# A change to a kernel

A Trainium2 kernel in raw Bass. Each change is traced through the code before it is run; then its result is given, and at the end why.

## The inputs

From the reference program:

~~~python
D_MODEL = 1024
BATCH = 1
SEQ = 256
DEPTH = 2
GRID_W = 64
CTX_LEN = 256
D_CONV = 512
CONV_K = 31
D_SSD = 512
SSD_HEADDIM = 64
SSD_HEADS = D_SSD // SSD_HEADDIM
SSD_GROUPS = 2
SSD_STATE = 128
SSD_CONV_K = 5
SSD_CHUNK = 128
D_BC = SSD_GROUPS * SSD_STATE
D_XBC = D_SSD + 2 * D_BC
D_MIX = D_CONV + D_SSD
D_IN = 2 * D_CONV + D_SSD + D_XBC + 2 * SSD_HEADS
MOE_GROUPS = 4
MOE_PER_GROUP = 4
N_EXPERTS = MOE_GROUPS * MOE_PER_GROUP
MOE_TOPK = 2
EXPERT_FF = 256
RMS_EPS = 1e-6
LN_EPS = 1e-5
DEPTH_2 = 4
CHUNK = 64
N_MIXERS = 3
EPS = 1e-6
N_FOX = (DEPTH_2 + 2) // 3
N_S5 = (DEPTH_2 + 1) // 3
N_POOL = DEPTH_2 // 3
FOX_HEADS = 16
FOX_HEAD_DIM = D_MODEL // FOX_HEADS
Q_BLOCK = 128
FOX_IN = 3 * D_MODEL + FOX_HEADS
FORGET_BIAS_CENTER = 3.0
S5_GROUP = 16
S5_GROUPS = D_MODEL // S5_GROUP
S5_STATE = 64
S5_DT_MIN = 1e-3
S5_DT_MAX = 1e-1
POOL_WINDOWS = (2, 4, 8, 16)
POOL_GROUPS = len(POOL_WINDOWS)
POOL_WIDTH = D_MODEL // POOL_GROUPS
F32 = jnp.float32
def setup_inputs(seed=0):
    out = dict(first_inputs(seed))
    for name, value in second_inputs(seed + 1).items():
        if name != "x":
            out[name + "_2"] = value
    return out
def setup_inputs(seed=0):
    import zlib
    import numpy as np
    out = dict(_drawn_inputs(seed))
    spreads = {}
    factors = {'g_mix': 3.019,
     'conv_ln_g': 5.606,
     'conv_ln_b': 5.427,
     'ssd_conv_b': 7.797,
     'd_skip': 64.0,
     'ssd_norm_g': 8.363,
     'b_router_group': 39.857,
     'b_router_expert': 27.828,
     's5_a_re_2': 64.0,
     's5_b_re_2': 2.92,
     's5_b_im_2': 2.849,
     's5_c_re_2': 2.9,
     's5_c_im_2': 2.858,
     'pool_b_2': 8.0,
     'g_ffn': 4.906,
     'conv_b': 2.727}
    for name, (base, spread) in spreads.items():
        noise = np.random.default_rng([zlib.crc32(name.encode()), seed]).standard_normal(out[name].shape)
        drawn = base * np.exp(spread * noise) if base else spread * noise
        out[name] = jnp.asarray(drawn.astype(out[name].dtype))
    for name, factor in factors.items():
        out[name] = (out[name] * factor).astype(out[name].dtype)
    return out
~~~

## The kernel

This version passes the check below. Parts that the changes do not touch are left out, as marked.

~~~python
import math
from contextlib import ExitStack
import numpy as np
import concourse.bass as bass
import concourse.mybir as mybir
ALU = mybir.AluOpType
ACT = mybir.ActivationFunctionType
AX = mybir.AxisListType
F32 = mybir.dt.float32
BF16 = mybir.dt.bfloat16
F32R = mybir.dt.float32r
I32 = mybir.dt.int32
P = 128
D = 1024
KC = D // P
T = 256
TB = T // P
GRID_W = 64
ROWS = T // GRID_W
DEPTH = 2
TAPS = 31
HALF = TAPS // 2
STAPS = 5
HEADS = 8
HD = 64
EXPERTS = 16
# ... lines 27 to 32 stand in the diff
S5_LEVELS = 8
BATCH = 4
POOLS = 4
RING = 4
HIGH = 2
TCOLS = 2 * P
TILE = KC * TCOLS
# ... lines 40 to 59 left out
for _n, _s in VEC_SHAPES:
    VEC_AT[_n] = (_at, _s)
# ... lines 62 to 68 stand in the diff
    CON_AT[_n] = (_at, _s)
    _at += int(np.prod(_s))
NCON = _at
def const_arrays():
    i = np.arange(P)
    up = (i[:, None] <= i[None, :]).astype(np.float32)
    lo = (i[:, None] >= i[None, :]).astype(np.float32)
    one = np.ones((P, P), np.float32)
    c = {
        "ident": np.eye(P, dtype=np.float32),
# ... lines 79 to 84 stand in the diff
    }
    con = np.concatenate([c[n].reshape(P, -1) for n, _ in CONSTS], 1).astype(np.float32)
# ... lines 87 to 89 left out
    return con, masks.astype(mybir.dt.np(BF16)), np.ascontiguousarray(pool)
ADA_TILES = 6 * D // TCOLS
# ... lines 92 to 98 stand in the diff
        plan += [(("win", l), WIN_TILES, WIN_TILES * l)]
# ... lines 100 to 106 stand in the diff
        elif i == 1:
            plan += [(("s5in", i), HALF_D, 0), (("glu", i), 2 * HALF_D, 0)]
# ... lines 109 to 113 left out
TILE_AT, SPLIT_AT, DOWN_AT = {}, {}, {}
SPLIT, SHARED, DOWNS = [], [], 0
_at = 0
for _n, _k, _ in PLAN:
    TILE_AT[_n], SPLIT_AT[_n] = _at, len(SPLIT)
    for _i in range(_k):
# ... lines 120 to 126 stand in the diff
def shared(c):
    return SHARED[c] > (SHARED[c - 1] if c else 0)
def program(nc, dram, out, known):
    ctx = ExitStack()
    seen, count, sems = {}, {}, {}
    def sem(name):
        if name not in sems:
            sems[name] = ctx.enter_context(nc.semaphore(name))
            count[name] = 0
        return sems[name]
    def done(name, key=None, by=1):
        s = sem(name)
        count[name] += by
        seen[name, key] = count[name]
        return s, by
    def at(name, key=None):
        return sem(name), known.get((name, key), 1)
    def loop_base(name, key, total):
        sem(name)
        seen[name, key] = count[name]
        count[name] += total
        return seen[name, key]
    def base(name, key):
        sem(name)
        return known.get((name, key), 0)
    with ctx:
        def sb(name, shape, dt=F32):
            return ctx.enter_context(nc.sbuf_tensor(name, [P] + list(shape), dt))
# ... lines 155 to 159 left out
        high = [sb(f"high{i}", [TILE]) for i in range(HIGH)]
        dring, dring_r = zip(*(shared_sb(f"dring{i}", [D]) for i in range(RING)))
        dhigh = [sb(f"dhigh{i}", [D]) for i in range(HIGH)]
# ... lines 163 to 166 left out
        HT, HT_r = shared_sb("HT", [KC, 2 * T])
        MIX, MIX_r = shared_sb("MIX", [KC, 2 * T])
        wide = sb("wide", [4160])
        border, border_r = shared_sb("border", [3176])
        zs_b = sb("zs_b", [4 * 2 * T])
        ssdb, ssdb_r = shared_sb("ssdb", [KC * 2 * T])
        sig = sb("sig", [2, 2 * T])
# ... lines 174 to 180 left out
        aneg = sb("aneg", [2, 16])
        nacum = sb("nacum", [TB, 16])
# ... lines 183 to 189 stand in the diff
            o, s = VEC_AT[name]
            x = vec[:, o:o + int(np.prod(s))]
            return x if len(s) == 1 else x.rearrange("p (a b) -> p a b", a=s[0])
        def k(name):
            o, s = CON_AT[name]
            return con[:, o:o + int(np.prod(s))]
        identb, mask_f, mask_b, zeros = msk[:, 0:P], msk[:, P:2 * P], msk[:, 2 * P:3 * P], msk[:, 3 * P:]
        ident = k("ident")
        def view(buf, off, *shape):
            x = buf[:, off:off + int(np.prod(shape))]
            names = "abcd"[:len(shape)]
            if len(shape) == 1:
                return x
            return x.rearrange(f"p ({' '.join(names)}) -> p {' '.join(names)}",
                               **dict(zip(names[:-1], shape[:-1])))
# ... lines 205 to 211 left out
        dec_f0, dec_f1 = view(wide, 0, 2, T), view(wide, 512, 2, P)
        dec_b1, dec_b0 = view(wide, 768, 2, T), view(wide, 1280, 2, P)
# ... lines 214 to 220 stand in the diff
        xtok, btok = view(ssdb, 0, TB, 512), view(ssdb, 1024, TB, 2, P)
# ... lines 222 to 246 left out
        counts = view(border, 0, POOLS, T)
# ... lines 248 to 253 stand in the diff
            nc.tensor.wait_ge(sem("low_pool"), c + 1 + RING * g)
            return r(high[c % HIGH][:]), r(ring_r[SPLIT[c] % RING][:])
        def make_low(eng, engine, c, g=0):
            if engine == "dve" and not shared(c):
                return
            cut = TILE // 2 if shared(c) else 0
            at_ = slice(0, cut) if engine == "dve" else slice(cut, TILE)
            w, h = ring[SPLIT[c] % RING][:, at_], high[c % HIGH][:, at_]
            eng.wait_ge(sem("high"), c + 1 + RING * g)
            low = r(ring_r[SPLIT[c] % RING][:, at_])
            eng.tensor_tensor(low, w, h, ALU.subtract).then_inc(sem(f"low_{engine}"), 1)
        def make_down_low(eng, engine, d, g=0):
            at_ = slice(0, D // 2) if engine == "dve" else slice(D // 2, D)
            w, h = dring[d % RING][:, at_], dhigh[d % HIGH][:, at_]
            eng.wait_ge(sem("down_high"), d + 1 + RING * g)
            low = r(dring_r[d % RING][:, at_])
            eng.tensor_tensor(low, w, h, ALU.subtract).then_inc(sem(f"down_low_{engine}"), 1)
        def slices_loop(eng, slices, one, apart=0):
# ... lines 272 to 274 left out
            with eng.Fori(apart, turns) as g:
                for j in range(RING):
# ... lines 277 to 282 stand in the diff
                if t >= RING:
                    sp.wait_ge(sem("tile_free"), t - RING + 1 + RING * g)
                sp.dma_start(ring[t % RING][:], src).then_inc(sem(f"tile_loaded{t % RING}"), 16)
            def load_down(d, src, g=0):
# ... lines 287 to 293 stand in the diff
                    d0 = DOWN_AT[name]
# ... lines 295 to 315 left out
        def _(pool):
# ... lines 317 to 322 left out
            def swiglu(name, slices):
                c0, d0 = SPLIT_AT[name], DOWN_AT[name]
                def one(j, g):
                    if c0 + j + 2 < len(SPLIT):
                        make_low(pool, "pool", c0 + j + 2, g)
                    if j + 1 < slices:
# ... lines 329 to 334 stand in the diff
                for n in range(S5_LEVELS):
# ... lines 336 to 348 left out
            def clear_wide(key, after):
                pool.wait_ge(*after)
                nc.gpsimd.memset(wide[:], 0.0).then_inc(*done("wide_zero", key))
            nc.gpsimd.memset(border[:], 0.0).then_inc(*done("border_zero", 0))
            make_low(pool, "pool", 0)
            make_low(pool, "pool", 1)
# ... lines 355 to 362 stand in the diff
            tiles(("foxin", 0))
# ... lines 364 to 370 left out
            tiles(("foxout", 0))
            swiglu(("ffn", 0), FFN_SLICES)
            pool.wait_ge(*at("x_ready", (("ffn", 0), KC - 1)))
            pool.dma_start(bblk, dram["s5_b"]).then_inc(*done("s5_loaded", 0, 16))
            pool.dma_start(cT, dram["s5_c"]).then_inc(*done("s5_loaded", 1, 16))
            tiles(("s5in", 1))
# ... lines 377 to 380 left out
            tiles(("glu", 1))
# ... lines 382 to 386 left out
            tiles(("foxin", 3))
            tiles(("foxout", 3))
            swiglu(("ffn", 3), FFN_SLICES)
        mm = nc.tensor.matmul
        @block.tensor
        def _(pe):
            def mm3(o, a, b, first, last, **kw):
                mm(o, a[0], b[0], start=first, stop=last and bool(kw), **kw)
                mm(o, a[0], b[1], start=False, stop=last and bool(kw), **kw)
                return mm(o, a[1], b[0], start=False, stop=last, **kw)
# ... lines 397 to 412 left out
                    i.then_inc(sem("tile_free"), 1)
# ... lines 414 to 539 left out
            def wout(l, tok):
                groups = [(lambda bank: bank[:, 0:tok.stop], by_column(HT_r, MIX_r, tok, j % 2)) for j in range(KC)]
                project(("wout", l), groups, [0, 1, 2, 3], lambda c: at("mixed", (l, c)),
                        lambda j: at("res_dve", (("wout", l), j)))
            def router(l, blocks):
# ... lines 545 to 564 stand in the diff
                for c in range(KC):
                    pe.wait_ge(*ready(c))
                def gate_up(j, g):
                    wh, wl = low_ready(c0 + j, g)
                    for m in range(2):
                        for c in range(KC):
                            a = slice(c * TCOLS + m * P, c * TCOLS + m * P + P)
                            i = mm3(ps[4 + j % 2][:, m * T:m * T + T], (wh[:, a], wl[:, a]), (r(xh(c)), r(xl(c))),
                                    c == 0, c == KC - 1)
                    i.then_inc(sem("tile_free"), 1)
                def down(j, g):
                    d = d0 + j
                    pe.wait_ge(sem("down_low_dve"), d + 1 + RING * g)
                    pe.wait_ge(sem("down_low_pool"), d + 1 + RING * g)
                    pe.wait_ge(sem("hidden"), hid0 + j + 1 + RING * g)
                    dh, dl = r(dhigh[d % HIGH][:]), r(dring_r[d % RING][:])
# ... lines 581 to 584 left out
                    i.then_inc(sem("down_free"), 1)
# ... lines 586 to 716 left out
                nc.tensor.sem_inc(sem("tile_free"), 1)
# ... lines 718 to 720 left out
            pe.wait_ge(sem("vec_loaded"), 16 * 2)
            for l in range(DEPTH):
                both, last = slice(0, 2 * T), l == DEPTH - 1
# ... lines 724 to 736 left out
                mean4(("ssd_ms", l), lambda c: sq[:, 4 + c, tok], 6, tok, lambda c: at("ssd_sq", l))
# ... lines 738 to 747 stand in the diff
                mean_square(name, slice(0, T))
# ... lines 749 to 758 left out
        act_fn = nc.scalar.activation
        @block.scalar
        def _(act):
# ... lines 762 to 769 left out
            def make_high(c, g=0):
                if c >= len(SPLIT):
                    return
                t = SPLIT[c]
                act.wait_ge(sem(f"tile_loaded{t % RING}"), 16 * (t // RING + 1) + 16 * g)
                if c >= HIGH:
                    act.wait_ge(sem("tile_free"), SPLIT[c - HIGH] + 1 + RING * g)
                nc.scalar.copy(r(high[c % HIGH][:]), ring[t % RING][:]).then_inc(sem("high"), 1)
            def make_down_high(d, g=0):
                act.wait_ge(sem(f"down_loaded{d % RING}"), 16 * (d // RING + 1) + 16 * g)
                if d >= HIGH or not isinstance(g, int):
                    act.wait_ge(sem("down_free"), d - HIGH + 1 + RING * g)
                nc.scalar.copy(r(dhigh[d % HIGH][:]), dring[d % RING][:]).then_inc(sem("down_high"), 1)
            def ada(l):
                for j in range(ADA_TILES):
                    act.wait_ge(sem("tile_free"), TILE_AT["ada", l] + j + 1)
# ... lines 786 to 789 left out
                        act.wait_ge(sem("vec_loaded"), 32)
# ... lines 791 to 881 left out
            def mixer_norms(l, tok):
# ... lines 883 to 887 left out
                act_fn(rms[:, tok], ps[7][:, tok], ACT.Sqrt, bias=k("eps5")).then_inc(*done("ln_root", l))
                act.wait_ge(*at("mean4", ("ssd_ms", l)))
                act.wait_ge(*at("ln_rstd", l))
                act_fn(rms[:, tok], ps[6][:, tok], ACT.Sqrt, bias=k("eps6")).then_inc(*done("ssd_root", l))
# ... lines 892 to 896 left out
                for c in range(KC):
                    if c >= 4:
                        act.wait_ge(*at("ssd_out", (l, c - 4)))
                    nc.scalar.copy(r(HT_r[:, c, tok]), MIX[:, c, tok]).then_inc(*done("mix_high", (l, c)))
            def router(l):
# ... lines 902 to 912 stand in the diff
                def one(j, g):
                    act.wait_ge(sem("tile_free"), t0 + j + 1 + RING * g)
                    act_fn(gact[:, j % 2, :], ps[4 + j % 2][:, 0:T], ACT.Silu).then_inc(sem("gate_act"), 1)
                    make_high(c0 + j + 2, g)
                    if j + 1 < slices:
                        make_down_high(d0 + j + 1, g)
# ... lines 919 to 923 left out
            def fox(i_layer):
                for j in range(24):
                    act.wait_ge(*proj_at(("foxin", i_layer), j))
                    bank = ps[j % 4]
# ... lines 928 to 934 left out
                    tiles_after(("foxin", i_layer), j)
# ... lines 936 to 961 left out
                    tiles_after(("s5in", 1), j)
# ... lines 963 to 976 left out
                    tiles_after(("glu", 1), 2 * j + 1)
# ... lines 978 to 980 left out
            act.wait_ge(sem("x_loaded"), 16)
            act.wait_ge(sem("con_loaded"), 16)
            act.wait_ge(sem("vec_loaded"), 32)
            for l in range(DEPTH):
# ... lines 985 to 988 left out
                squares(("mix", l), slice(0, 2 * T),
                        (lambda c: at("x_ready", (("moe", l - 1, 1), c))) if l else lambda c: (sem("x_loaded"), 16))
# ... lines 991 to 1001 left out
                for a in range(HALF_D):
                    tiles_after(("wout", l), 2 * a + 1)
# ... lines 1004 to 1012 stand in the diff
                squares(name, slice(0, T), lambda c: at("x_ready", (("ffn", i_layer - 1), c) if i_layer else ("first", c)))
# ... lines 1014 to 1026 left out
        stt, tt, ts = nc.vector.scalar_tensor_tensor, nc.vector.tensor_tensor, nc.vector.tensor_scalar
        tss = nc.vector.tensor_single_scalar
        @block.vector
        def _(dve):
            dve.wait_ge(sem("con_loaded"), 16)
            dve.wait_ge(sem("vec_loaded"), 32)
            dve.wait_ge(sem("x_loaded"), 16)
# ... lines 1034 to 1244 left out
            def router(l, n):
# ... lines 1246 to 1266 left out
                tt(rt[:, 1, 0:n, 4:8], a(2), mx.to_broadcast([P, n, 4]), ALU.subtract).then_inc(*done("rt_shift", l))
                first_max(a(4), a(5), a(2), mx, n)
                stt(a(6), a(4), -BIG, a(2), ALU.mult, ALU.add)
                dve.drain()
# ... lines 1271 to 1276 stand in the diff
                tt(a(10), rt[:, 2, 0:n, 4:8], a(7), ALU.mult)
# ... lines 1278 to 1282 left out
                dve.drain()
# ... lines 1284 to 1307 stand in the diff
                    if c0 + j + 2 < len(SPLIT):
# ... lines 1309 to 1311 left out
                    dve.drain()
# ... lines 1313 to 1323 stand in the diff
            def fox(i_layer):
                j_fox = i_layer // 3
                tiles(("foxin", i_layer))
# ... lines 1327 to 1407 left out
                tiles(("s5in", 1))
# ... lines 1409 to 1457 left out
                    tiles(("glu", 1), j)
# ... lines 1459 to 1491 left out
            for l in range(DEPTH):
# ... lines 1493 to 1509 left out
                dve.drain()
# ... lines 1511 to 1518 stand in the diff
            dve.drain()
            for c in range(KC):
                stt(XT2[:, c, :], XT2[:, c, :], v("g_final")[:, c:c + 1], rstd[:, 0:T], ALU.mult, ALU.mult)\
                    .then_inc(*done("x_ready", ("first", c)))
            dve.drain()
            for i_layer in range(4):
# ... lines 1525 to 1530 left out
                else:
# ... lines 1532 to 1538 stand in the diff
    return seen
def win_taken(l, j):
    ch = W_IN_ORDER[j]
    return ("gated", (l, ch)) if ch < 4 else ("win_act", (l, j))
def lay_out(a):
# ... lines 1544 to 1552 left out
    def slices(w, n):
        return [cols(w[:, TCOLS * i:TCOLS * i + TCOLS]) for i in range(n)]
    def gate_up(g, u, j):
        return cols(np.concatenate([g[:, P * j:P * j + P], u[:, P * j:P * j + P]], 1))
# ... lines 1557 to 1622 left out
    dram = {n: nc.dram_tensor(f"in_{n}", x.shape, mybir.dt.from_np(x.dtype), kind="ExternalInput").ap()
            for n, x in arrays.items()}
# ... lines 1625 to 1636 left out
~~~

## The check

Each version is built for the chip and then run in the instruction-level simulator with its race detector on. The run must end, and the outputs must be finite and agree with the reference within bounds. A version can fail by a data race, a semaphore race, a deadlock, NaN or inf, wrong values, a read of memory that it has not written, or a refusal by the build. The simulator fills memory that was never written with NaN and refuses most reads of bytes that still belong to an earlier tile.

## Change 1, to the kernel above

~~~diff
--- before.py
+++ after.py
@@ -27,6 +27,9 @@
 FF = P
 EXPERT_FF = 256
 SLICES = EXPERTS * EXPERT_FF // FF
+PER_BLOCK = EXPERT_FF // FF
+OVER = 8
+OVER_SLICES = OVER * PER_BLOCK
 FFN_SLICES = 2816 // FF
 FOX_HEADS = 16
 S5_CH = 32
@@ -62,7 +65,8 @@
     _at += int(np.prod(_s))
 NVEC = _at
 CONSTS = ([("ident", (P,)), ("fw4", (4, P)), ("bw4", (4, P)), ("mean1024", (P,)), ("mean512", (P,)),
-           ("first4", (4,)), ("eps6", (1,)), ("eps5", (1,)), ("halfpi", (1,))])
+           ("first4", (4,)), ("first_row", (EXPERTS,)), ("over_row", (EXPERTS,)), ("expert_id", (EXPERTS,)),
+           ("block_id", (OVER,)), ("eps6", (1,)), ("eps5", (1,)), ("halfpi", (1,))])
 CON_AT = {}
 _at = 0
 for _n, _s in CONSTS:
@@ -79,6 +83,10 @@
         "fw4": np.concatenate([up, up, one, one], 1),
         "bw4": np.concatenate([one, one, lo, lo], 1),
         "mean1024": one / D, "mean512": one / (D // 2),
+        "first_row": np.broadcast_to(np.arange(EXPERTS, dtype=np.float32) * P - 1, (P, EXPERTS)),
+        "over_row": np.broadcast_to((EXPERTS - 1 - np.arange(EXPERTS, dtype=np.float32)) * P, (P, EXPERTS)),
+        "expert_id": np.broadcast_to(np.arange(EXPERTS, dtype=np.float32), (P, EXPERTS)),
+        "block_id": np.broadcast_to(np.arange(OVER, dtype=np.float32), (P, OVER)),
         "first4": np.broadcast_to(np.arange(4, 0, -1, dtype=np.float32), (P, 4)),
         "eps6": np.full((P, 1), 1e-6, np.float32), "eps5": np.full((P, 1), 1e-5, np.float32),
         "halfpi": np.full((P, 1), math.pi / 2, np.float32),
@@ -92,7 +100,7 @@
 WIN_TILES = len(W_IN_ORDER) // 2
 HALF_D = D // TCOLS
 RAW = ("ada", "poolw")
-WITH_DVE = ("moe", "ffn", "foxin", "foxout", "s5in", "glu")
+WITH_DVE = ("moe", "over", "ffn", "foxin", "foxout", "s5in", "glu")
 def tile_plan():
     plan = [(("ada", 0), ADA_TILES, 0)]
     for l in range(DEPTH):
@@ -100,7 +108,7 @@
         if l + 1 < DEPTH:
             plan += [(("ada", l + 1), ADA_TILES, ADA_TILES * (l + 1))]
         plan += [(("wout", l), HALF_D, HALF_D * l)]
-        plan += [(("moe", l, s), SLICES, SLICES * l) for s in (range(2) if l == 0 else range(1))]
+        plan += [(("moe", l), SLICES, SLICES * l), (("over", l), OVER_SLICES, SLICES * l)]
     for i in range(4):
         if i in (0, 3):
             plan += [(("foxin", i), 3 * HALF_D, 3 * HALF_D * (i // 3)), (("foxout", i), HALF_D, HALF_D * (i // 3))]
@@ -120,7 +128,7 @@
         if _n[0] not in RAW:
             SPLIT.append(_at + _i)
             SHARED.append((SHARED[-1] if SHARED else 0) + (_n[0] in WITH_DVE))
-    if _n[0] in ("moe", "ffn"):
+    if _n[0] in ("moe", "over", "ffn"):
         DOWN_AT[_n] = DOWNS
         DOWNS += _k
     _at += _k
@@ -183,7 +191,6 @@
         wst = sb("wst", [2, TB, 16])
         rt = sb("rt", [4, 4, 20])
         rs1 = sb("rs1", [16, 4, 4])
-        comb = sb("comb", [4, 16])
         s5p = sb("s5p", [20, S5_CH])
         ps = [ctx.enter_context(nc.psum_tensor(f"bank{b}", [P, 512], F32)) for b in range(8)]
         def v(name):
@@ -214,7 +221,20 @@
         off_f, off_b = view(wide, 1536, 2, T), view(wide, 2048, 2, T)
         mix0, mix1 = view(wide, 2560, 2, T), view(wide, 3072, 2, T)
         part0, part1 = view(wide, 3584, 2, P), view(wide, 3840, 2, P)
-        cw = view(wide, 0, EXPERTS, T)
+        htok, ytok = view(wide, 0, 2 * TB, D), view(wide, 0, 2, 2, D)
+        xrows, yrows = view(zs_b, 0, 2, D), view(ssdb, 0, 2, D)
+        xT = HT_r[:].rearrange("p a b -> p (a b)").rearrange("p (q h c t) -> p q h c t", q=2, h=2, c=KC)
+        hrows = view(border, 1536, 2, P)
+        sigf = sig[:].rearrange("p a b -> p (a b)")
+        pick, picked, row = view(sigf, 0, 2, 4, EXPERTS), view(sigf, 128, 4, EXPERTS), view(sigf, 192, 4, EXPERTS)
+        past, extra, prod = view(sigf, 256, 4, EXPERTS), view(sigf, 320, 4, EXPERTS), view(sigf, 384, 2, 4, EXPERTS)
+        slot_f, weight = view(sigf, 512, 2, 4), view(sigf, 520, 2, 4)
+        in_block, below = view(sigf, 528, OVER, EXPERTS), view(sigf, 656, OVER, EXPERTS)
+        over_f = view(sigf, 784, OVER)
+        slot, over_expert = view(sigf, 792, 2, 4).bitcast(I32), view(sigf, 800, OVER).bitcast(I32)
+        overflow = view(sigf, 808, 1).bitcast(I32)
+        x_slots = nc.dram_tensor("x_slots", ((EXPERTS + OVER) * P, D), F32, kind="Internal").ap()
+        y_slots = nc.dram_tensor("y_slots", ((EXPERTS + OVER) * P, D), F32, kind="Internal").ap()
         hid = view(border_r, 0, 2, 2, T)
         gact = view(border, 1024, 2, T)
         hraw = view(border, 1536, T)
@@ -248,6 +268,8 @@
         def proj_at(name, j):
             return at("proj", (name, j)) if j % 2 == 0 else (sem("tile_free"), TILE_AT[name] + j // 2 + 1)
         block = ctx.enter_context(nc.Block())
+        def sum_at(c, stream=0):
+            return ps[c // 2 if stream == 0 else 7 - c // 2], (c % 2) * T
         def low_ready(c, g=0):
             if shared(c):
                 nc.tensor.wait_ge(sem("low_dve"), SHARED[c] + RING * g)
@@ -277,6 +299,15 @@
                     one(j, g)
             for j in range(turns * RING, slices):
                 one(j, 0)
+        def rows_loaded(name, b):
+            return sem(f"x_loaded{b % 2}_{name[0]}{name[1]}")
+        def if_overflow(eng, l, run, else_):
+            eng.wait_ge(*at("overflow", l))
+            blocks_ = eng.value_load(overflow[0:1, 0:1], min_val=0, max_val=OVER)
+            with eng.If(blocks_ > 0):
+                run()
+            with eng.Else():
+                else_()
         @block.sync
         def _(sp):
             def load(t, src, g=0):
@@ -287,7 +318,33 @@
                 if d >= RING:
                     sp.wait_ge(sem("down_free"), d - RING + 1 + RING * g)
                 sp.dma_start(dring[d % RING][:], src).then_inc(sem(f"down_loaded{d % RING}"), 16)
+            def over(name, first):
+                t0, d0, l = TILE_AT[name], DOWN_AT[name], name[1]
+                def run():
+                    for b in range(OVER):
+                        e = sp.value_load(over_expert[0:1, b:b + 1], min_val=0, max_val=EXPERTS - 1)
+                        for i in range(PER_BLOCK):
+                            j = PER_BLOCK * b + i
+                            load(t0 + j, dram["moe"][bass.ds(first + i + PER_BLOCK * e, 1)].rearrange("a p c -> p (a c)"))
+                            load_down(d0 + j, dram["moe_down"][bass.ds(first + i + PER_BLOCK * e, 1)].rearrange("a p c -> p (a c)"))
+                def skip():
+                    for i in range(RING):
+                        sp.wait_ge(sem(f"tile_loaded{i}"), 16 * ((t0 - i + RING - 1) // RING))
+                        sp.sem_inc(sem(f"tile_loaded{i}"), 16 * OVER_SLICES // RING)
+                        sp.wait_ge(sem(f"down_loaded{i}"), 16 * ((d0 - i + RING - 1) // RING))
+                        sp.sem_inc(sem(f"down_loaded{i}"), 16 * OVER_SLICES // RING)
+                if_overflow(sp, l, run, skip)
             for name, n, first in PLAN:
+                if name[0] == "over":
+                    over(name, first)
+                    continue
+                if name == ("wout", 0):
+                    sp.wait_ge(sem("vec_loaded"), 32)
+                    none = zeros.bitcast(F32).unsqueeze(1).to_broadcast([P, 4, D // 4])
+                    for slots_, b0 in ((x_slots, 0), (y_slots, EXPERTS)):
+                        rows = slots_.rearrange("(b p) (q c) -> p b q c", p=P, q=4)
+                        for b in range(b0, EXPERTS + OVER):
+                            sp.dma_start(rows[:, b], none).then_inc(sem("slots_cleared"), 16)
                 t0, src = TILE_AT[name], dram[name[0]]
                 if name in DOWN_AT:
                     downs = dram[name[0] + "_down"]
@@ -329,6 +386,57 @@
                         make_down_low(pool, "pool", d0 + j + 1, g)
                 make_down_low(pool, "pool", d0)
                 slices_loop(pool, slices, one)
+            def scatter(l, blocks):
+                pool.wait_ge(sem("slots_cleared"), 16 * (EXPERTS + 2 * OVER))
+                pool.wait_ge(*at("slots", l))
+                for b in range(blocks):
+                    pool.wait_ge(*at("h_tok", (l, b)))
+                    for i in range(2):
+                        pool.indirect_dma_start(x_slots, bass.IndirectOffsetOnAxis(slot[:, i, b:b + 1], 0), htok[:, b, :], None)\
+                            .then_inc(*done("x_scattered", (l, b, i), 16))
+                pool.wait_ge(*at("x_scattered", (l, blocks - 1, 1)))
+            def experts(name, blocks, row0):
+                c0, d0, slices, turned0 = SPLIT_AT[name], DOWN_AT[name], PER_BLOCK * blocks, base("x_turned", name)
+                def rows(b, g):
+                    src = x_slots[bass.ds(row0 + P * b + 2 * P * g, P)] if not isinstance(g, int) else \
+                        x_slots[row0 + P * b:row0 + P * b + P]
+                    pool.dma_start(xrows[:, b % 2, :], src).then_inc(rows_loaded(name, b), 16)
+                def one(j, g):
+                    if j + 2 < slices:
+                        make_low(pool, "pool", c0 + j + 2, g)
+                    if j + 1 < slices:
+                        make_down_low(pool, "pool", d0 + j + 1, g)
+                    if j % 2 == 0 and j // 2 + 2 < blocks:
+                        pool.wait_ge(sem("x_turned"), turned0 + j // 2 + 1 + RING // 2 * g)
+                        rows(j // 2 + 2, g)
+                if turned0:
+                    pool.wait_ge(sem("x_turned"), turned0)
+                for b in range(2):
+                    rows(b, 0)
+                if name[0] == "over":
+                    for a in range(2):
+                        make_low(pool, "pool", c0 + a)
+                make_down_low(pool, "pool", d0)
+                slices_loop(pool, slices, one)
+            def moe(l, blocks):
+                scatter(l, blocks)
+                experts(("moe", l), EXPERTS, 0)
+                name = ("over", l)
+                def skip():
+                    pool.drain()
+                    pool.sem_inc(sem("low_pool"), OVER_SLICES)
+                    pool.sem_inc(sem("down_low_pool"), OVER_SLICES)
+                if_overflow(pool, l, lambda: experts(name, OVER, EXPERTS * P), skip)
+                for a in range(2):
+                    make_low(pool, "pool", SPLIT_AT[name] + OVER_SLICES + a)
+                for p in range(2):
+                    pool.wait_ge(sem(f"y_stored{p}"), base(f"y_stored{p}", name) + 16 * OVER // 2)
+                for b in range(blocks):
+                    if b >= 2:
+                        pool.wait_ge(*at("y_turned", (l, b - 2)))
+                    for i in range(2):
+                        pool.indirect_dma_start(ytok[:, b % 2, i, :], None, y_slots, bass.IndirectOffsetOnAxis(slot[:, i, b:b + 1], 0))\
+                            .then_inc(*done("y_tok", (l, b, i), 16))
             def rotations(b, batch):
                 tab = table[b]
                 ptt = nc.gpsimd.tensor_tensor
@@ -355,8 +463,7 @@
             for l in range(DEPTH):
                 tiles(("win", l), lambda: clear_wide(l, at("mean_square", ("mix", l))))
                 tiles(("wout", l))
-                for s in range(2 if l == 0 else 1):
-                    swiglu(("moe", l, s), SLICES)
+                moe(l, 2 * TB if l == 0 else TB)
                 if l == 0:
                     pool.wait_ge(*at("x_ready", (("moe", 0, 1), KC - 1)))
                     nc.gpsimd.memset(border[:], 0.0).then_inc(*done("border_zero", 1))
@@ -545,20 +652,96 @@
                 for c in range(KC):
                     pe.wait_ge(*at("normed", (("ffn", l), c)))
                 small_rows(6, 0, 20, v(f"w_rt{l}"), MIX_r, HT_r, blocks).then_inc(*done("logits", l))
-            def comb_rows(l, s):
-                pe.wait_ge(*at("comb", l))
-                for j in range(EXPERTS // 2):
-                    if j >= 2:
-                        pe.wait_ge(*at("cw_sb", (l, s, j - 2)))
-                    for e in range(2):
-                        for b in range(TB):
-                            at_e = comb[:, 2 * s + b, 2 * j + e:2 * j + e + 1]
-                            i = mm(ps[6 + j % 2][:, e * T + b * P:e * T + b * P + P],
-                                   at_e.to_broadcast([P, P]), ident, start=True, stop=True)
-                    i.then_inc(*done("cw", (l, s, j)))
+            def tokens(l, blocks):
+                for b in range(blocks):
+                    if b >= 2:
+                        pe.wait_ge(*at("h_tok", (l, b - 2)))
+                    t = slice(b * P, b * P + P)
+                    for c in range(KC):
+                        o = ps[2 * (b % 2) + c // 4][:, (c % 4) * P:(c % 4) * P + P]
+                        mm(o, MIX_r[:, c, t], ident, start=True, stop=False)
+                        i = mm(o, HT_r[:, c, t], ident, start=False, stop=True)
+                    i.then_inc(*done("h_turned", (l, b)))
+                fw = k("fw4")
+                up, one = fw[:, 0:P], fw[:, 2 * P:3 * P]
+                pe.wait_ge(*at("picks", l))
+                for b in range(blocks):
+                    o = ps[6][:, 128 + EXPERTS * b:128 + EXPERTS * b + EXPERTS]
+                    for b2 in range(b + 1):
+                        mm(o, up if b2 == b else one, picked[:, b2, :], start=b2 == 0, stop=b2 == b)
+                for b in range(blocks):
+                    i = mm(ps[6][:, 256:256 + EXPERTS], one, picked[:, b, :], start=b == 0, stop=b == blocks - 1)
+                i.then_inc(*done("ranks", l))
+            def experts(name, blocks):
+                c0, d0, slices = SPLIT_AT[name], DOWN_AT[name], PER_BLOCK * blocks
+                split0, raw0, hid0, taken0 = (base(x, name) for x in ("x_split", "hid_raw", "hidden", "out_taken"))
+                loop_base("x_turned", name, blocks)
+                loop_base("hid_turned", name, slices)
+                def turn_rows(b, g):
+                    pe.wait_ge(rows_loaded(name, b), 16 * (b // 2 + 1) + 16 * g)
+                    if split0 or b or not isinstance(g, int):
+                        pe.wait_ge(sem("x_split"), split0 + b + RING // 2 * g)
+                    for c in range(KC):
+                        i = nc.tensor.transpose(ps[6 + c // 4][:, (c % 4) * P:(c % 4) * P + P],
+                                                xrows[:, b % 2, c * P:c * P + P], ident)
+                    i.then_inc(sem("x_turned"), 1)
+                def gate_up(j, g, half):
+                    b = j // 2
+                    wh, wl = low_ready(c0 + j, g)
+                    pe.wait_ge(sem("x_split"), split0 + b + 1 + RING // 2 * g)
+                    for c in range(half * KC // 2, (half + 1) * KC // 2):
+                        a = slice(c * TCOLS, c * TCOLS + TCOLS)
+                        i = mm3(ps[4 + j % 2][:, 0:TCOLS], (r(xT[:, b % 2, 0, c, :]), r(xT[:, b % 2, 1, c, :])),
+                                (wh[:, a], wl[:, a]), c == 0, c == KC - 1)
+                    if half:
+                        i.then_inc(sem("tile_free"), 1)
+                def turn_hidden(j, g):
+                    pe.wait_ge(sem("hid_raw"), raw0 + j + 1 + RING * g)
+                    nc.tensor.transpose(ps[4 + j % 2][:, TCOLS:TCOLS + P], hrows[:, j % 2, :], ident).then_inc(sem("hid_turned"), 1)
+                def down(j, g):
+                    d, b = d0 + j, j // 2
+                    if j % 2 == 0 and (taken0 or b >= 2 or not isinstance(g, int)):
+                        pe.wait_ge(sem("out_taken"), taken0 + b - 1 + RING // 2 * g)
+                    pe.wait_ge(sem("down_low_dve"), d + 1 + RING * g)
+                    pe.wait_ge(sem("down_low_pool"), d + 1 + RING * g)
+                    pe.wait_ge(sem("hidden"), hid0 + j + 1 + RING * g)
+                    dh, dl = r(dhigh[d % HIGH][:]), r(dring_r[d % RING][:])
+                    h = (r(hid[:, j % 2, 0, 0:P]), r(hid[:, j % 2, 1, 0:P]))
+                    for n in range(2):
+                        a = slice(n * D // 2, (n + 1) * D // 2)
+                        i = mm3(ps[2 * (b % 2) + n][:], h, (dh[:, a], dl[:, a]), j % 2 == 0, j % 2 == 1)
+                    i.then_inc(sem("down_free"), 1)
+                def one(j, g):
+                    if j % 2 == 0 and j // 2 + 1 < blocks:
+                        turn_rows(j // 2 + 1, g)
+                    if j + 1 < slices:
+                        gate_up(j + 1, g, 0)
+                    turn_hidden(j, g)
+                    if j + 1 < slices:
+                        gate_up(j + 1, g, 1)
+                    down(j, g)
+                turn_rows(0, 0)
+                gate_up(0, 0, 0)
+                gate_up(0, 0, 1)
+                slices_loop(pe, slices, one, 0 if taken0 else 1)
+            def moe(l, blocks):
+                tokens(l, blocks)
+                experts(("moe", l), EXPERTS)
+                def skip():
+                    pe.drain()
+                    for name, n in (("tile_free", OVER_SLICES), ("down_free", OVER_SLICES), ("x_turned", OVER),
+                                    ("hid_turned", OVER_SLICES)):
+                        pe.sem_inc(sem(name), n)
+                if_overflow(pe, l, lambda: experts(("over", l), OVER), skip)
+                pe.wait_ge(sem("out_taken"), base("out_taken", ("over", l)) + OVER)
+                for b in range(blocks):
+                    pe.wait_ge(*at("y_sum", (l, b)))
+                    for c in range(KC):
+                        bank, col = sum_at(c, b // TB)
+                        i = nc.tensor.transpose(bank[:, col + (b % TB) * P:col + (b % TB) * P + P],
+                                                ytok[:, b % 2, 0, c * P:c * P + P], ident)
+                    i.then_inc(*done("y_turned", (l, b)))
             def swiglu(name, slices, xh, xl, ready):
-                if name == ("moe", 0, 1):
-                    pe.wait_ge(*at("x_ready", (("moe", 0, 0), KC - 1)))
                 c0, d0, hid0 = SPLIT_AT[name], DOWN_AT[name], base("hidden", name)
                 for b in range(4):
                     mm(ps[b][:], zeros[:, 0:P], zeros, start=True, stop=True)
@@ -738,10 +921,7 @@
                 wout(l, tok)
                 mean_square(("ffn", l), tok)
                 router(l, 2 if last else 4)
-                for s in range(1 if last else 2):
-                    comb_rows(l, s)
-                    swiglu(("moe", l, s), SLICES, lambda c, s=s: MIX_r[:, c, s * T:s * T + T],
-                           lambda c, s=s: HT_r[:, c, s * T:s * T + T], lambda c: at("cw_sb", (l, s, EXPERTS // 2 - 1)))
+                moe(l, TB if last else 2 * TB)
             mean_square(("final1",), slice(0, T))
             for i_layer in range(4):
                 name = (("fox", 0), ("s5",), ("pool",), ("fox", 3))[i_layer]
@@ -902,11 +1082,68 @@
                 act.wait_ge(*at("rt_shift", l))
                 act_fn(rt[:, 2, :, 0:4], rt[:, 1, :, 0:4], ACT.Exp)
                 act_fn(rt[:, 2, :, 4:8], rt[:, 1, :, 4:8], ACT.Exp).then_inc(*done("rt_exp", l))
-            def comb_rows(l, s):
-                for j in range(EXPERTS // 2):
-                    act.wait_ge(*at("cw", (l, s, j)))
-                    nc.scalar.copy(cw[:, 2 * j:2 * j + 2, :].rearrange("p a b -> p (a b)"), ps[6 + j % 2][:])\
-                        .then_inc(*done("cw_sb", (l, s, j)))
+            def experts(name, blocks, row0):
+                t0, c0, d0, slices = TILE_AT[name], SPLIT_AT[name], DOWN_AT[name], PER_BLOCK * blocks
+                turned0, hid_turned0 = base("x_turned", name), base("hid_turned", name)
+                taken0 = loop_base("out_taken", name, blocks)
+                stored0 = [loop_base(f"y_stored{p}", name, 16 * blocks // 2) for p in range(2)]
+                loop_base("gate_act", name, slices)
+                loop_base("x_high", name, blocks)
+                loop_base("hid_high", name, slices)
+                def split_rows(b, g):
+                    act.wait_ge(sem("x_turned"), turned0 + b + 1 + RING // 2 * g)
+                    for n in range(2):
+                        i = nc.scalar.copy(r(xT[:, b % 2, 0, 4 * n:4 * n + 4, :].rearrange("p a b -> p (a b)")), ps[6 + n][:])
+                    i.then_inc(sem("x_high"), 1)
+                def store(b, g):
+                    act.wait_ge(sem("down_free"), d0 + 2 * b + 2 + RING * g)
+                    if stored0[b % 2] or b >= 2 or not isinstance(g, int):
+                        act.wait_ge(sem(f"y_stored{b % 2}"), stored0[b % 2] + 16 * (b // 2) + 16 * g)
+                    for n in range(2):
+                        i = nc.scalar.copy(yrows[:, b % 2, n * D // 2:(n + 1) * D // 2], ps[2 * (b % 2) + n][:])
+                    i.then_inc(sem("out_taken"), 1)
+                    act.wait_ge(sem("out_taken"), taken0 + b + 1 + RING // 2 * g)
+                    dst = y_slots[row0 + P * b:row0 + P * b + P] if isinstance(g, int) else \
+                        y_slots[bass.ds(row0 + P * b + 2 * P * g, P)]
+                    act.dma_start(dst, yrows[:, b % 2, :]).then_inc(sem(f"y_stored{b % 2}"), 16)
+                def one(j, g):
+                    act.wait_ge(sem("tile_free"), t0 + j + 1 + RING * g)
+                    act_fn(gact[:, j % 2, 0:P], ps[4 + j % 2][:, 0:P], ACT.Silu).then_inc(sem("gate_act"), 1)
+                    if j + 2 < slices:
+                        make_high(c0 + j + 2, g)
+                    act.wait_ge(sem("hid_turned"), hid_turned0 + j + 1 + RING * g)
+                    nc.scalar.copy(r(hid[:, j % 2, 0, 0:P]), ps[4 + j % 2][:, TCOLS:TCOLS + P]).then_inc(sem("hid_high"), 1)
+                    if j % 2 == 0 and j // 2 + 1 < blocks:
+                        split_rows(j // 2 + 1, g)
+                    if j + 1 < slices:
+                        make_down_high(d0 + j + 1, g)
+                    if j % 2:
+                        store(j // 2, g)
+                if name[0] == "over":
+                    for a in range(2):
+                        make_high(c0 + a)
+                make_down_high(d0)
+                split_rows(0, 0)
+                slices_loop(act, slices, one, 0 if taken0 else 1)
+            def moe(l, blocks):
+                for b in range(blocks):
+                    act.wait_ge(*at("h_turned", (l, b)))
+                    for n in range(2):
+                        i = nc.scalar.copy(htok[:, b, n * D // 2:(n + 1) * D // 2], ps[2 * (b % 2) + n][:])
+                    i.then_inc(*done("h_tok", (l, b)))
+                experts(("moe", l), EXPERTS, 0)
+                name = ("over", l)
+                def skip():
+                    act.drain()
+                    for n, by in (("high", OVER_SLICES), ("down_high", OVER_SLICES), ("gate_act", OVER_SLICES),
+                                  ("hid_high", OVER_SLICES), ("x_high", OVER), ("out_taken", OVER)):
+                        act.sem_inc(sem(n), by)
+                    for p in range(2):
+                        act.wait_ge(sem(f"y_stored{p}"), base(f"y_stored{p}", name))
+                        act.sem_inc(sem(f"y_stored{p}"), 16 * OVER // 2)
+                if_overflow(act, l, lambda: experts(name, OVER, EXPERTS * P), skip)
+                for a in range(2):
+                    make_high(SPLIT_AT[name] + OVER_SLICES + a)
             def swiglu(name, slices):
                 t0, c0, d0 = TILE_AT[name], SPLIT_AT[name], DOWN_AT[name]
                 loop_base("gate_act", name, slices)
@@ -1004,9 +1241,7 @@
                 squares(("ffn", l), tok, lambda c: at("res_dve", (("wout", l), c)))
                 split_high(("ffn", l), MIX_r, HT, bias(1), 1 if last else 2)
                 router(l)
-                for s in range(1 if last else 2):
-                    comb_rows(l, s)
-                    swiglu(("moe", l, s), SLICES)
+                moe(l, TB if last else 2 * TB)
             squares(("final1",), slice(0, T), lambda c: at("x_ready", (("moe", 1, 0), c)))
             for i_layer in range(4):
                 name = (("fox", 0), ("s5",), ("pool",), ("fox", 3))[i_layer]
@@ -1271,6 +1506,11 @@
                 nc.vector.tensor_reduce(m2, a(6), AX.X, ALU.max)
                 dve.drain()
                 first_max(a(7), a(8), a(6), m2, n)
+                for g in range(4):
+                    for i, hot in enumerate((a(4), a(7))):
+                        tt(pick[:, i, 0:n, 4 * g:4 * g + 4], hot, a(0)[:, :, g:g + 1].to_broadcast([P, n, 4]), ALU.mult)
+                dve.drain()
+                tt(picked[:, 0:n, :], pick[:, 0, 0:n, :], pick[:, 1, 0:n, :], ALU.add).then_inc(*done("picks", l))
                 dve.wait_ge(*at("rt_exp", l))
                 nc.vector.tensor_reduce(gs, rt[:, 2, 0:n, 0:4], AX.X, ALU.add)
                 tt(a(9), rt[:, 2, 0:n, 4:8], a(4), ALU.mult)
@@ -1284,24 +1524,105 @@
                 tt(wsum, wsum, gs, ALU.mult)
                 dve.drain()
                 nc.vector.reciprocal(wsum, wsum)
-                tt(a(9), a(9), a(10), ALU.add)
-                dve.drain()
-                tt(a(9), a(9), wsum.to_broadcast([P, n, 4]), ALU.mult)
-                dve.drain()
-                for g in range(4):
-                    i = tt(comb[:, 0:n, 4 * g:4 * g + 4], a(9), a(0)[:, :, g:g + 1].to_broadcast([P, n, 4]), ALU.mult)
-                i.then_inc(*done("comb", l))
-            def swiglu(name, slices, weighted):
+                dve.drain()
+                for i, w in enumerate((w1, w2)):
+                    tt(weight[:, i, 0:n].unsqueeze(2), w, wsum, ALU.mult)
+                dve.wait_ge(*at("ranks", l))
+                rank = ps[6][:, 128:128 + EXPERTS * n].rearrange("p (a b) -> p a b", a=n)
+                total = ps[6][:, 256:256 + EXPERTS]
+                blocks_, upto, before, shift = (extra[:, i, :] for i in range(4))
+                tss(past[:, 0:n, :], rank, P + 0.5, ALU.is_gt)
+                tss(blocks_, total, P + 0.5, ALU.is_gt)
+                for m in (2, 3):
+                    dve.drain()
+                    stt(blocks_, total, m * P + 0.5, blocks_, ALU.is_gt, ALU.add)
+                dve.drain()
+                nc.vector.tensor_tensor_scan(upto, k("fw4")[:, 2 * P:2 * P + EXPERTS], blocks_, 0.0, ALU.mult, ALU.add)
+                dve.drain()
+                tt(before, upto, blocks_, ALU.subtract)
+                dve.drain()
+                stt(shift, before, float(P), k("over_row"), ALU.mult, ALU.add)
+                dve.drain()
+                per = lambda x: x.unsqueeze(1).to_broadcast([P, n, EXPERTS])
+                tt(row[:, 0:n, :], past[:, 0:n, :], per(shift), ALU.mult)
+                dve.drain()
+                tt(row[:, 0:n, :], row[:, 0:n, :], rank, ALU.add)
+                dve.drain()
+                tt(row[:, 0:n, :], row[:, 0:n, :], per(k("first_row")), ALU.add)
+                dve.drain()
+                for i in range(2):
+                    tt(prod[:, i, 0:n, :], pick[:, i, 0:n, :], row[:, 0:n, :], ALU.mult)
+                dve.drain()
+                nc.vector.tensor_reduce(slot_f[:, :, 0:n], prod[:, :, 0:n, :], AX.X, ALU.add)
+                dve.drain()
+                nc.vector.tensor_copy(slot[:, :, 0:n], slot_f[:, :, 0:n]).then_inc(*done("slots", l))
+                ids, by_e = k("block_id").unsqueeze(2).to_broadcast([P, OVER, EXPERTS]), \
+                    lambda x: x.unsqueeze(1).to_broadcast([P, OVER, EXPERTS])
+                tt(in_block, ids, by_e(before), ALU.is_ge)
+                tt(below, ids, by_e(upto), ALU.is_lt)
+                dve.drain()
+                tt(in_block, in_block, below, ALU.mult)
+                dve.drain()
+                tt(in_block, in_block, by_e(k("expert_id")), ALU.mult)
+                dve.drain()
+                nc.vector.tensor_reduce(over_f, in_block, AX.X, ALU.add)
+                dve.drain()
+                nc.vector.tensor_copy(over_expert, over_f)
+                nc.vector.tensor_copy(overflow, upto[:, EXPERTS - 1:EXPERTS])
+                dve.drain().then_inc(*done("overflow", l))
+            def experts(name, blocks):
+                c0, d0, slices = SPLIT_AT[name], DOWN_AT[name], PER_BLOCK * blocks
+                act0, high0, hid_high0 = (base(x, name) for x in ("gate_act", "x_high", "hid_high"))
+                for n, total in (("x_split", blocks), ("hid_raw", slices), ("hidden", slices)):
+                    loop_base(n, name, total)
+                def split_rows(b, g):
+                    dve.wait_ge(sem("x_high"), high0 + b + 1 + RING // 2 * g)
+                    for n in range(2):
+                        hi, lo = (xT[:, b % 2, i, 4 * n:4 * n + 4, :].rearrange("p a b -> p (a b)") for i in range(2))
+                        i = tt(r(lo), ps[6 + n][:], hi, ALU.subtract)
+                    i.then_inc(sem("x_split"), 1)
+                def one(j, g):
+                    dve.wait_ge(sem("gate_act"), act0 + j + 1 + RING * g)
+                    tt(hrows[:, j % 2, :], gact[:, j % 2, 0:P], ps[4 + j % 2][:, P:TCOLS], ALU.mult).then_inc(sem("hid_raw"), 1)
+                    if j + 2 < slices:
+                        make_low(dve, "dve", c0 + j + 2, g)
+                    dve.wait_ge(sem("hid_high"), hid_high0 + j + 1 + RING * g)
+                    tt(r(hid[:, j % 2, 1, 0:P]), ps[4 + j % 2][:, TCOLS:TCOLS + P], hid[:, j % 2, 0, 0:P], ALU.subtract)\
+                        .then_inc(sem("hidden"), 1)
+                    if j % 2 == 0 and j // 2 + 1 < blocks:
+                        split_rows(j // 2 + 1, g)
+                    if j + 1 < slices:
+                        make_down_low(dve, "dve", d0 + j + 1, g)
+                if name[0] == "over":
+                    for a in range(2):
+                        make_low(dve, "dve", c0 + a)
+                make_down_low(dve, "dve", d0)
+                split_rows(0, 0)
+                slices_loop(dve, slices, one)
+            def moe(l, blocks):
+                experts(("moe", l), EXPERTS)
+                name = ("over", l)
+                def skip():
+                    dve.drain()
+                    for n, by in (("low_dve", OVER_SLICES), ("down_low_dve", OVER_SLICES), ("x_split", OVER),
+                                  ("hid_raw", OVER_SLICES), ("hidden", OVER_SLICES)):
+                        dve.sem_inc(sem(n), by)
+                if_overflow(dve, l, lambda: experts(name, OVER), skip)
+                for a in range(2):
+                    make_low(dve, "dve", SPLIT_AT[name] + OVER_SLICES + a)
+                for b in range(blocks):
+                    dve.wait_ge(*at("y_tok", (l, b, 1)))
+                    y1, y2 = ytok[:, b % 2, 0, :], ytok[:, b % 2, 1, :]
+                    tss(y1, y1, weight[:, 0, b:b + 1], ALU.mult)
+                    dve.drain()
+                    stt(y1, y2, weight[:, 1, b:b + 1], y1, ALU.mult, ALU.add).then_inc(*done("y_sum", (l, b)))
+            def swiglu(name, slices):
                 c0, d0, act0 = SPLIT_AT[name], DOWN_AT[name], base("gate_act", name)
                 loop_base("hidden", name, slices)
                 def one(j, g):
                     dve.wait_ge(sem("gate_act"), act0 + j + 1 + RING * g)
                     tt(hraw, gact[:, j % 2, :], ps[4 + j % 2][:, T:2 * T], ALU.mult)
                     dve.drain()
-                    if weighted:
-                        e = j // 2 + RING // 2 * g
-                        tt(hraw, hraw, cw[:, e, :], ALU.mult)
-                        dve.drain()
                     nc.vector.tensor_copy(r(hid[:, j % 2, 0, :]), hraw)
                     dve.drain()
                     tt(r(hid[:, j % 2, 1, :]), hraw, hid[:, j % 2, 0, :], ALU.subtract).then_inc(sem("hidden"), 1)
@@ -1313,11 +1634,14 @@
                 make_down_low(dve, "dve", d0)
                 slices_loop(dve, slices, one)
             def add_sum(name, gates=None, stream=0):
-                slices = SLICES if gates is not None else FFN_SLICES
-                dve.wait_ge(sem("down_free"), DOWN_AT[name] + slices)
+                if gates is None:
+                    dve.wait_ge(sem("down_free"), DOWN_AT[name] + FFN_SLICES)
+                else:
+                    dve.wait_ge(*at("y_turned", (name[1], TB * stream + TB - 1)))
                 for c in range(KC):
                     x = XT[:, c, stream * T:stream * T + T]
-                    p = ps[c // 2][:, (c % 2) * T:(c % 2) * T + T]
+                    bank, col = sum_at(c, stream)
+                    p = bank[:, col:col + T]
                     i = tt(x, p, x, ALU.add) if gates is None else stt(x, p, gates(c), x, ALU.mult, ALU.add)
                     i.then_inc(*done("x_ready", (name, c)))
                 dve.drain()
@@ -1511,8 +1835,8 @@
                 router(l, 2 * streams)
                 if l == 0:
                     s5_powers()
+                moe(l, TB * streams)
                 for s in range(streams):
-                    swiglu(("moe", l, s), SLICES, True)
                     add_sum(("moe", l, s), lambda c: mod[l][:, 40 + c, s:s + 1], s)
             dve.wait_ge(*at("root", ("final1",)))
             nc.vector.reciprocal(rstd[:, 0:T], rms[:, 0:T])
@@ -1532,7 +1856,7 @@
                     pooling()
                 dve.drain()
                 scale(("ffn2", i_layer), 1, lambda c, s: v(f"ffn_g{i_layer}")[:, c:c + 1], None, H2h)
-                swiglu(("ffn", i_layer), FFN_SLICES, False)
+                swiglu(("ffn", i_layer), FFN_SLICES)
                 add_sum(("ffn", i_layer))
             scale(("final2",), 1, lambda c, s: v("fin_g")[:, c:c + 1])
             dve.drain().then_inc(*done("x_ready", "end"))
~~~

### Trace

1. The hunks, in diff order.
 - Constants: `OVER` = 8, `PER_BLOCK` = 2, `OVER_SLICES` = 16. `CONSTS` gains 16+16+16+8 = 56 floats per partition.
 - Plan: one `("moe", l)` of 32 slices and one `("over", l)` of 16, in `SPLIT`, `SHARED` and `DOWN_AT`.
 - Buffers: `comb` and `cw` go. New views lie on `wide`, `zs_b`, `ssdb`, `HT_r`, `border` and `sig`, with DRAM `x_slots` and `y_slots` of 3072 rows.
 - Helpers: `sum_at`, `rows_loaded`, `if_overflow`.
 - SP: dynamic loads or a skip, plus 32 clearing DMAs.
 - Pool: scatter, row loads, gather on `y_tok`.
 - PE: `tokens`, `experts`, `moe` on banks 0-7.
 - ACT: copies, stores, skip.
 - DVE: ranks, slots, `experts`, weighted sum, `add_sum` on `y_turned`.

2. Views. `htok` and `ytok` are 4096 floats in `wide` of 4160. `xrows` fills the 2048 of `zs_b`. `yrows` takes 2048 of 4096 in `ssdb`. `xT` is 2·2·8·128 = 4096, the size of `HT_r`. The last `sigf` view ends at 809 of 1024. `hrows` takes 1536..1792 of `border`, after `gact` at 1024..1536. These fit and do not overlap wrongly.

3. Slots. `picked` times `up` gives an inclusive rank, with `one` for earlier blocks. For expert e and rank 129, row = 129 + 128e − 1 + 128·before + (15 − e)·128 = 2048 + 128·before, which is the first overflow block. Overflow blocks are at most 7, since there are 1024 picks in all. Block ids come from `before <= o < upto`. The arithmetic holds. `w1` and `w2` are set in left-out lines.

4. Does the read of `a(7)` for `pick` need a drain? `first_max(a(4), ...)` was already followed directly by `stt(a(6), a(4), ...)`, a dependent read, so its result is usable at return. A drain separates `pick` from `picked`.

5. Clearing. Blocks: 24 for `x_slots` and 8 for `y_slots`, total 32, so 512 = `16 * (EXPERTS + 2 * OVER)`. Pool waits for that full total before the scatter. The main 2048 rows of `y_slots` are stored by each `("moe", l)` run of `experts`. No gathered row is unwritten.

6. Scatter. Eight indirect DMAs (l = 0) go out on `x_scattered`. The only wait is `at("x_scattered", (l, blocks - 1, 1))` = 128, the total of all issued by then. Only full completion of all eight meets it. Rows are unique per pick.

7. PSUM at the start of `experts`. Could `turn_rows(0, 0)` overwrite bank 6 while DVE reads `rank` and `total`? `turn_rows` waits for `rows_loaded`, whose DMA follows `scatter`, which waits `slots`; DVE increments that after its last read of both. `down` of block 0 writes banks 0 and 1, and the same chain includes every `h_tok`. Closed.

8. Slices, j = 0. PE runs gate_up(0); ACT waits `tile_free`, writes `gact`; DVE writes `hrows` and `hid_raw`; PE runs half of gate_up(1) into bank 5, then `turn_hidden` into bank 4 columns 256:384; ACT copies the high part, DVE the low part and `hidden`; `down(0)` waits for it. At j = 1, gate_up(2) returns to bank 4, whose readers ended before `hidden` = 1. Block 1 is turned at j = 0 and split before gate_up(2) needs it. No cycle appears. The number of turns is in left-out lines.

9. Row loads. `x_loaded{b % 2}_...` has one DMA in flight per semaphore: `rows(2)` waits `x_turned` ≥ `turned0` + 1, so block 0 had already landed. The PE wait is 16·(b//2 + 1) + 16g. `y_stored{b % 2}` likewise: ACT waits for the earlier store of that parity before reusing `yrows`.

10. Skip counts. SP waits for all earlier loads of each ring slot, then adds 16·16/4 = 64 to each `tile_loaded` and `down_loaded`. Pool, DVE, ACT and PE drain and add 16 per slice semaphore and 8 per block semaphore. ACT waits for `y_stored{p}` at its base and adds 64, equal to four overflow stores of that parity. Both branches leave the same totals on these semaphores.

11. Gather, l = 0. Pool's loop waits only under `if b >= 2:`. So b = 0 issues i = 0 and i = 1, and b = 1 issues two more, all without a wait between, all with `.then_inc(*done("y_tok", (l, b, i), 16))`. `done` uses the single semaphore `y_tok`; recorded totals are 16, 32, 48, 64.

12. DVE's first wait is `dve.wait_ge(*at("y_tok", (l, b, 1)))`, value 32 for b = 0. Must the two DMAs of b = 0 be what meets 32? The Trainium skill (DMA: Bandwidth & Descriptors) states that each of up to 16 engines posts its own +1, and that with two DMAs in flight on one semaphore a wait for the earlier's total can pass through the later's engine completions. Here four DMAs can supply 64 increments towards 32. Sixteen from b = 1 with sixteen from b = 0 meet it.

13. Does issue on one Pool queue save it? The same page says nothing orders DMAs across the 16 engines, so an engine that is ahead may post for b = 1 while another still owes b = 0. No intervening semaphore exists: `y_stored` is waited before the loop, and `y_turned` gates only b ≥ 2. Consequently `tss(y1, y1, weight[:, 0, b:b + 1], ...)` may read `ytok[:, 0]` while it is being written.

14. Later trips. For b = 2 Pool waits for `y_turned` of block 0 but not for block 1's gathers. DVE's wait of 64 for b = 1 can then meet increments of b = 2. In layer 1, blocks = 2 and the first pattern recurs. This differs from the scatter in step 6, where the wait covers everything in flight, and from steps 9's per-parity semaphores.

15. The tail. PE waits for `out_taken` in full before transposing into banks 0-3 (stream 0) and 7-4 (stream 1). `add_sum` waits for the second block of its stream, and PE's increments arrive in order. Nothing further fails there.

16. Weighing. Slot arithmetic, bank reuse, branch totals and loop order close. The `y_tok` wait at 32 with 64 possible increments is the standing fault; it is present at the first layer's gather on every run, although stale data need not appear each time. The associated unsafe read of `ytok` follows from it, so the semaphore race is named first. The remaining doubt is whether the detector treats gathers on one Pool queue as ordered. The forecast is a semaphore race on `y_tok`.

Verdict before the run: it fails with a semaphore race (chance of passing: 27 in 100).

### Result

The version failed with a semaphore race.

~~~text
SemaphoreRace: DVE (I-16813) waits for semaphore $132 y_tok >= 32, which can be met by Pool (I-1780) (incremented it to 16), Pool (I-1783) (incremented it to 32) and also by Pool (I-1786) (incremented it to 48), Pool (I-1789) (incremented it to 64): on hardware the wait may pass after either.
~~~

## Trying a fix

Steps 11 to 14 found this fault. DVE's wait `y_tok` >= 32 is block 0's total of 16 and 32, while block 1's 48 and 64 are already in flight. A repair can keep another block's increments out of that count; one semaphore per `ytok` half does.

~~~diff
--- before.py
+++ after.py
@@ -437,5 +437,5 @@
                     for i in range(2):
                         pool.indirect_dma_start(ytok[:, b % 2, i, :], None, y_slots, bass.IndirectOffsetOnAxis(slot[:, i, b:b + 1], 0))\
-                            .then_inc(*done("y_tok", (l, b, i), 16))
+                            .then_inc(*done(f"y_tok{b % 2}", (l, b, i), 16))
             def rotations(b, batch):
                 tab = table[b]
@@ -1612,5 +1612,5 @@
                     make_low(dve, "dve", SPLIT_AT[name] + OVER_SLICES + a)
                 for b in range(blocks):
-                    dve.wait_ge(*at("y_tok", (l, b, 1)))
+                    dve.wait_ge(*at(f"y_tok{b % 2}", (l, b, 1)))
                     y1, y2 = ytok[:, b % 2, 0, :], ytok[:, b % 2, 1, :]
                     tss(y1, y1, weight[:, 0, b:b + 1], ALU.mult)
~~~

Each parity counts 32 per block, and DVE waits for that whole amount. Block 2 or 3 is issued only after `y_turned` of the block two earlier, which follows DVE's wait through `y_sum`; layer 1 starts later still. One more semaphore is needed. The main risk is a hidden fault: stream 1 sums now sit in banks 7 to 4, and left-out lines decide when PE next writes those banks. That keeps the chance below certainty. Chance of passing: 85 in 100.

The patched version passed the check.

The run confirms that the `y_tok` race is gone and that no hidden fault shows, the feared bank overlap included; the patched version was not run on a chip. The patch cures the fault. The two edits were tested together, and neither makes sense alone. Both gathers of a block and both halves of `ytok` can still be in flight, so no overlap is given up; the cost is one more semaphore.

## Why change 1 failed

The deciding rule, for a wait on DMAs not yet known complete, is that a DMA's increment which the wait did not count is safe only when it is ordered after that wait, or after the increments that the wait counted. Block 1's gathers were ordered after neither. Before the change there was no gather: the expert sums stayed in PSUM, and `add_sum` waited for `down_free`.

A chip could be harmed: `tss(y1, ...)` may read `ytok` rows that have not landed. The Trainium skill (DMA: Bandwidth & Descriptors) reports stale data from this pattern on trn2; for this kernel that is not run.

The trace in hindsight. The forecast was right, and steps 11 to 13 decided it. Step 14's later case, block 2 filling block 1's wait of 64, is not in the message, but follows from the code and is also removed by the patched version. Step 8 left the loop's turn count to left-out lines, step 3 left `w1` and `w2` there, and step 4 inferred the behaviour of `first_max` from a neighbouring call. The result settles the doubt in step 16: the checker does not treat gathers on one Pool queue as completing in order.

To carry over. At every wait, list the DMAs that can be in flight on its semaphore. If the wait counts only some of them, either order the others after the wait or after the completion of the counted ones, or give them a semaphore of their own, such as one per buffer slot. Issue from one queue does not give that order.
